# A change to a kernel

A Trainium2 kernel in raw Bass. Each change is traced through the code before it is run; then its result is given, and at the end why.

## The inputs

From the reference program:

~~~python
D_MODEL = 1024
BATCH = 1
SEQ = 128
DEPTH = 1
DEC_BATCH = 1
DEC_SEQ = 512
PAST_LEN = 128
GRID_W = 64
EPS = 1e-6
D_A = D_MODEL // 4
NH_A = 4
HD_A = D_A // NH_A
CHUNK = 128
D_B = D_MODEL // 2
HD_B = 64
NH_B = D_B // HD_B
NA_WIN_R = 8
NA_WIN_C = 16
ATTN_SCALE = HD_B ** -0.5
D_C = D_MODEL - D_A - D_B
SSM_CH = 16
SSM_G = D_C // SSM_CH
SSM_P = 64
DT_MIN = 0.001
DT_MAX = 0.1
D_IN = 2 * D_A + 3 * D_B + D_C
IN_SPLITS = (2 * D_A, 2 * D_A + D_B, 2 * D_A + 2 * D_B, 2 * D_A + 3 * D_B)
N_EXPERTS = 64
TOP_K = 8
N_EXP_GROUPS = 8
TOPK_GROUPS = 4
D_EXPERT = 256
D_SHARED = 256
ROUTE_SCALE = 2.5
MOE_BLOCK = 128
kernel_name = 'hybrid_prefix_diffusion_step'
~~~

The reference program's inputs, by name, type and shape:

~~~text
x_prompt: float32 [1, 128, 1024]
x_sample: float32 [1, 512, 1024]
cache_k: float32 [1, 1, 128, 8, 64]
cache_v: float32 [1, 1, 128, 8, 64]
state_ssm_re: float32 [1, 1, 2, 16, 64]
state_ssm_im: float32 [1, 1, 2, 16, 64]
c: float32 [1, 1024]
c_ctx: float32 [1024]
g_pre_mix: float32 [1, 1024]
g_post_mix: float32 [1, 1024]
g_pre_ffn: float32 [1, 1024]
g_post_ffn: float32 [1, 1024]
w_ada: float32 [1, 1024, 6144]
b_ada: float32 [1, 6144]
w_in: float32 [1, 1024, 2304]
w_out: float32 [1, 1024, 1024]
sgu_g: float32 [1, 256]
w_sp: float32 [1, 4, 128, 128]
b_sp: float32 [1, 4, 128]
rpb: float32 [1, 8, 15, 31]
ssm_a_re: float32 [1, 2, 16, 64]
ssm_a_im: float32 [1, 2, 16, 64]
ssm_log_dt: float32 [1, 2, 16]
ssm_b_re: float32 [1, 2, 16, 64, 16]
ssm_b_im: float32 [1, 2, 16, 64, 16]
ssm_c_re: float32 [1, 2, 16, 16, 64]
ssm_c_im: float32 [1, 2, 16, 16, 64]
ssm_d: float32 [1, 256]
w_glu: float32 [1, 256, 256]
b_glu: float32 [1, 256]
w_router: float32 [1, 1024, 64]
b_router: float32 [1, 64]
w_e_gate: float32 [1, 64, 1024, 256]
w_e_up: float32 [1, 64, 1024, 256]
w_e_down: float32 [1, 64, 256, 1024]
w_s_gate: float32 [1, 1024, 256]
w_s_up: float32 [1, 1024, 256]
w_s_down: float32 [1, 256, 1024]
~~~

## The kernel

This version passes the check below. Parts that the changes do not touch are left out, as marked.

~~~python
from contextlib import ExitStack
import numpy as np
import concourse.bass as bass
from concourse import mybir
F32 = mybir.dt.float32
BF16 = mybir.dt.bfloat16
I32 = mybir.dt.int32
ALU = mybir.AluOpType
ACT = mybir.ActivationFunctionType
AX = mybir.AxisListType
P = 128
D = 1024
KD = D // P
LAT, CTX = 512, 128
TOK = LAT + CTX
NT = TOK // P
CTX_T = NT - 1
D_A, D_B, D_C = 256, 512, 256
# ... lines 19 to 22 left out
WIN = 16
QC = P // GR
KC = 32
KC0 = [0, 8, 24, 32]
KEYS = GR * KC
KIND = [0, 1, 1, 2]
SHIFT = 16
BW = SHIFT + KC
# ... lines 31 to 35 left out
SL = CL + 1 + CC + 1
NR = SL - 1
NE, TOPK, NG, TOPG = 64, 8, 8, 4
# ... lines 39 to 61 left out
class Chain:
    def __init__(self, sem):
        self.sem, self.n = sem, 0
# ... lines 65 to 67 left out
    def __call__(self, ins):
        self.n += 1
        ins.then_inc(self.sem, 1)
        self.eng.wait_ge(self.sem, self.n)
def project(nc, k, a):
    bank, ring, hT, ident = k.bank, k.ring, k.hT, k.ident
    scope = ExitStack()
    sem = k.scoped_sem(scope)
    sb = k.scoped(scope)
    X = k.mixed_flat.rearrange("p (t n) -> p t n", t=NT)
# ... lines 78 to 84 left out
    ss, rms, rstd = (sb(n, [P, NT]) for n in ("ss", "rms", "rstd"))
# ... lines 86 to 109 left out
    junk = A[:, 2048:2048 + D]
# ... lines 111 to 149 left out
    at = {job: n for n, job in enumerate(jobs)}
# ... lines 151 to 153 left out
    before = {what: [w for w, z in loads if z == slot and use_of[w] == use_of[what] - 1] for what, slot in loads}
# ... lines 155 to 158 left out
    block = scope.enter_context(nc.Block())
    @block.sync
    def _(sp):
        for v, c in enumerate((a["c_ctx"].rearrange("(p k) -> p k", k=KD), a["c"][0].rearrange("(p k) -> p k", k=KD))):
# ... lines 163 to 170 left out
        for t in range(NT):
            sp.dma_start(X[:, t, :], x_src[t]).then_inc(x_in[t], 16)
        load("ada", 0)
        load("ada", 1)
        sp.dma_start(bT[:, :, :], a["b_ada"][0][0:2 * D].rearrange("(g p k) -> p g k", g=2, k=KD)).then_inc(bT_in, 16)
# ... lines 176 to 179 left out
        n_in = 0
        def s5_load(dst, src):
            nonlocal n_in
            n_in += 1
            sp.dma_start(dst, src).then_inc(s5_in, 16)
        for i, prm in enumerate((a["ssm_a_re"], a["ssm_a_im"])):
# ... lines 186 to 190 left out
        for tile, pair in ((bre_im, (a["ssm_b_re"], a["ssm_b_im"])), (bim_re, (a["ssm_b_im"], a["ssm_b_re"]))):
            for h, prm in enumerate(pair):
                s5_load(tile[:, h * NS * CH:(h + 1) * NS * CH], prm[0].rearrange("d g p c -> (d g) (p c)"))
        for i, (top, low) in enumerate(((a["ssm_c_re"], a["ssm_c_im"]), (a["ssm_c_im"], a["ssm_c_re"]))):
            for h, prm in enumerate((top, low)):
# ... lines 196 to 199 left out
        assert n_in == NS5
# ... lines 201 to 245 left out
    def _(pool):
        pl = k.pool_chain.on(pool)
        pool.memset(cS[:, :, :], 0.0).then_inc(cs_zero, 1)
        pl(pool.memset(ident[:, :], 0.0))
        pl(pool.affine_select(out=ident[:, :], in_=ident[:, :], compare_op=ALU.not_equal, fill=1.0,
# ... lines 251 to 275 left out
        def fetch(c):
            part = slice(512 * c, 512 * c + 512)
            pool.dma_start(brow[:, c % 2, :], a["b_ada"][0][part].partition_broadcast(2)).then_inc(row_in[c % 2], 16)
            if c // 2 in group_gain:
                half = slice((c % 2) * 512, (c % 2) * 512 + 512)
                pool.dma_start(grow[:, c % 2, :], group_gain[c // 2][0][half].partition_broadcast(2)).then_inc(row_in[c % 2], 16)
# ... lines 282 to 302 left out
    def _(act):
# ... lines 304 to 317 left out
        for t in range(NT):
# ... lines 319 to 321 left out
            act.activation(junk, X[:, t, :], ACT.Square, accum_out=ss[:, t:t + 1]).then_inc(sq_done, 1)
        act.wait_ge(sq_done, NT)
        act.activation(rms[:, :], ss[:, :], ACT.Sqrt, bias=k.eps[:, :], scale=1.0 / D).then_inc(rms_done, 1)
        for n, (kind, i) in enumerate(jobs):
# ... lines 326 to 352 left out
            elif kind in "qk":
                j, part = i
                dst = k.qT if kind == "q" else k.kT
                tok = slice(0, LAT) if part == 0 else slice(LAT, TOK)
# ... lines 357 to 365 left out
            elif kind == "v":
# ... lines 367 to 370 left out
                dst = vt[i % 2] if i < CTX_T else k.vctx
                act.activation(dst[:, :], src[:, :], ACT.Copy).then_inc(acc_taken, 1)
                act.wait_ge(acc_taken, n + 1)
                to = k.vD[i * P:(i + 1) * P, :] if i < CTX_T else k.outs["new_v"][0, 0].rearrange("s h d -> s (h d)")
# ... lines 375 to 382 left out
    def _(dve):
# ... lines 384 to 386 left out
        v(dve.reciprocal(rstd[:, :], rms[:, :]))
        for t in range(NT):
            ts(X[:, t, :], X[:, t, :], rstd[:, t:t + 1], None, ALU.mult).then_inc(xn_ready, 1)
        dve.wait_ge(mt_ready, 4)
        dve.wait_ge(bT_in, 32)
        both = [P, 2, KD, 2]
# ... lines 393 to 396 left out
        for vec, tok in ((1, slice(0, LAT)), (0, slice(LAT, TOK))):
# ... lines 398 to 407 left out
        early, late = (bank[z][:, lo:lo + n * GD].rearrange("p (c g) -> p g c", g=GD) for z, lo, n in b2_at)
# ... lines 409 to 423 left out
        for i, dst in enumerate((C1, C2)):
# ... lines 425 to 480 left out
        def matrix(powers_r, powers_i, m1, m2, op):
            for d in range(2):
                g = slice(d * G, (d + 1) * G)
                w = slice(d * G * P, (d + 1) * G * P)
# ... lines 485 to 493 left out
        for g in range(G):
            last = tt(Dg[:, g, :], dB[:, g * CH:(g + 1) * CH], ident[0:CH, 0:CH], ALU.mult)
# ... lines 496 to 509 left out
        for _ in range(3):
# ... lines 511 to 517 left out
        while n <= CL:
# ... lines 519 to 534 left out
        gate = slice(D_A, 2 * D_A)
        dve.wait_ge(acc_taken, at[("pa", NT - 1)] + 1)
        for t in range(NT):
            last = dve.bn_stats(stats[:, t, :], k.z[:, t, gate])
# ... lines 539 to 546 left out
        half = WIN // 2
        ts(m1, dd, float(half), None, ALU.is_lt)
        v(ts(m2, jj[:, :], float(WIN), None, ALU.is_lt))
        v(tt(m1, m1, m2, ALU.max))
        v(ts(m2, dd, float(-half), None, ALU.is_ge))
# ... lines 552 to 555 left out
        ts(m1, dd, float(half), None, ALU.is_ge)
        v(ts(m2, jj[:, :], float(WIN), None, ALU.is_ge))
        v(tt(m1, m1, m2, ALU.max))
        v(ts(m2, dd, float(WIN + half), None, ALU.is_lt))
# ... lines 560 to 563 left out
        for t in range(NT):
            last = ts(k.z[:, t, gate], k.z[:, t, gate], mv[:, t, 0:1], grstd[:, t:t + 1], ALU.subtract, ALU.mult)
        v(last)
        dve.wait_ge(s5_in, 16 * NS5)
        tt(k.z[:, :, gate], k.z[:, :, gate], k.sgu_b[:, :].unsqueeze(1).to_broadcast([P, NT, D_A]),
# ... lines 569 to 576 left out
    def _(pe):
# ... lines 578 to 583 left out
        def end(ins):
            nonlocal n_job
            ins.then_inc(acc_ready, 1)
# ... lines 587 to 590 left out
        def ada(c):
# ... lines 592 to 597 left out
            end(last)
        def turned_sum(c):
            pe.wait_ge(acc_taken, at[("ada", c)] + 1)
            g, lane = c // 2, slice(64 * (c % 2), 64 * (c % 2) + 64)
# ... lines 602 to 605 left out
        def mod(c):
            pe.wait_ge(acc_taken, at[("ada", c)] + 1)
            end(pe.matmul(begin("mod", c)[0:2, :], lhsT=sel4[:, :], rhs=pt[c % 2][:, :], start=True, stop=True))
# ... lines 609 to 611 left out
        for t in range(NT):
            pe.wait_ge(xn_ready, t + 1)
            for h in range(2):
                out = begin("xT", (t, h))
                for kk in range(4):
                    last = pe.transpose(out[:, kk * P:(kk + 1) * P], X[:, t, 4 * h + kk:D:KD], ident[:, :])
                end(last)
# ... lines 619 to 626 left out
        for t in range(NT):
            if t == 2:
                pe.wait_ge(s5_in, 16 * NS5)
                for i in range(2):
                    pe.transpose(bank[5][:, i * GD:(i + 1) * GD], aa[:, i, :], ident[0:GD, 0:GD])
                pe.transpose(bank[5][:, 2 * GD:3 * GD], h0s[:, :], ident[0:GD, 0:GD]).then_inc(s5_t, 1)
                for c in range(CH):
                    pe.transpose(bank[3][:, c * GD:(c + 1) * GD], bre_im[:, c:2 * NS * CH:CH], ident[0:GD, 0:GD])
                for c in range(CH):
                    z, lo, _ = b2_at[c >= B2_EARLY]
                    col = lo + (c if c < B2_EARLY else c - B2_EARLY) * GD
                    last = pe.transpose(bank[z][:, col:col + GD], bim_re[:, c:2 * NS * CH:CH], ident[0:GD, 0:GD])
                last.then_inc(b_t, 1)
                for i, out in enumerate((bank[6], bank[4])):
                    for q in range(4):
                        last = pe.transpose(out[:, q * P:(q + 1) * P], cc[i][:, q, :], ident[:, :])
                last.then_inc(c_t, 1)
            out = begin("pa", t)
            for kk in range(KD):
                if t in (0, CTX_T):
# ... lines 647 to 649 left out
            end(last)
# ... lines 651 to 657 left out
        def s5_kernels():
            pe.wait_ge(X_ready, 1)
            for n in range(GD // 4):
                if n >= 2:
                    pe.wait_ge(XT_taken, n - 1)
                for g in range(4):
                    last = pe.transpose(bank[3 + n % 2][:, g * P:(g + 1) * P], A[:, (4 * n + g) * P:(4 * n + g + 1) * P],
                                        ident[:, :])
                last.then_inc(XT_t, 1)
            pe.wait_ge(XT_taken, GD // 4)
            for g in range(G):
                col = slice(g * CH, (g + 1) * CH)
# ... lines 670 to 675 left out
        def columns(what, w, js):
            for j in js:
                for part, (lo, n) in enumerate(((0, LAT), (LAT, CTX))):
                    out = begin(what, (j, part))
                    for kk in range(KD):
                        last = pe.matmul(out[:, 0:n], lhsT=w[:, kk, j * P:(j + 1) * P], rhs=hT[:, kk, lo:lo + n],
                                         start=(kk == 0), stop=(kk == KD - 1))
                    end(last)
        def channels(w, s2):
# ... lines 685 to 689 left out
            end(last)
# ... lines 691 to 715 left out
        for j in range(4):
            last = pe.transpose(out[:, j * P:(j + 1) * P], k.kT[:, j, LAT:TOK], ident[:, :])
        end(last)
        for h in range(NH_A):
            last = pe.transpose(bank[7][:, h * P:(h + 1) * P], k.wsp[:, h, :], ident[:, :])
        last.then_inc(wsp_t, 1)
        w = weights("in", 3)
        for t in range(NT):
# ... lines 724 to 727 left out
            end(last)
# ... lines 729 to 739 left out
def attend(nc, k, a):
    bank, psum, ident = k.bank, k.psum, k.ident
    scope = ExitStack()
    sem = k.scoped_sem(scope)
    sb = k.scoped(scope)
    NKEY = KEYS + P
# ... lines 746 to 760 left out
    lanes = [slice(0, HD), slice(HD, P)]
    block = scope.enter_context(nc.Block())
    def keys(u):
        return P if units[u][1] is None else NKEY
    def both(u):
        return psum[:, 2 * (u % 2):2 * (u % 2) + 2, 0:keys(u)]
# ... lines 767 to 769 left out
    def _(sp):
        sp.dma_start(cks[:, :], a["cache_k"][0, 0].rearrange("l h d -> l (h d)")).then_inc(cache_in, 16)
        sp.dma_start(cvs[:, :], a["cache_v"][0, 0].rearrange("l h d -> l (h d)")).then_inc(cache_in, 16)
        for m in range(3):
            sp.dma_start(k.ring[MAT_RING[m]][:, :], k.matD[m]).then_inc(k.mats_in, 16)
        for s in range(Q):
            sp.dma_start(k.near[s * CH:(s + 1) * CH, :, :].rearrange("p g (t c) -> p g t c", c=CH),
                         k.lagD[:, :, Q - 1 - s:2 * Q - 1 - s, :]).then_inc(k.near_in, 16)
    @block.gpsimd
    def _(pool):
        for hp in range(NH // 2):
            if hp >= 2:
                pool.wait_ge(bias_used, 4 * (hp - 1))
            for x in range(2):
                rows = skew[:, 2 * hp + x, :].rearrange("p (r j) -> p r j", j=BW)
                for kind, off in enumerate((SHIFT, SHIFT - QC // 2, SHIFT - QC)):
                    ins = pool.tensor_tensor(bias[hp % 2][:, x, kind, :].rearrange("p (r j) -> p r j", j=KC),
                                             rows[:, :, off:off + KC],
                                             k.maskA[:, kind, :].unsqueeze(1).to_broadcast([P, GR, KC]), ALU.add)
            ins.then_inc(bias_ready, 1)
    @block.scalar
    def _(act):
        act.wait_ge(ck_t, 1)
        act.activation(ckT[:, :, :], bank[7].rearrange("p (h n) -> p h n", h=4), ACT.Copy).then_inc(ck_taken, 1)
        def exps(u):
            act.wait_ge(max_ready, u + 1)
            if u >= 2:
                act.wait_ge(t_ready, u - 1)
            for x in range(2):
                last = act.activation(prob[u % 2][:, x, 0:keys(u)], both(u)[:, x, :], ACT.Exp, bias=nmax[:, u % 2, x:x + 1],
                                      accum_out=psum_[:, u % 2, x:x + 1])
            last.then_inc(exp_ready, 1)
        def transposed(u):
            act.wait_ge(t_ready, u + 1)
            if u >= 2:
                act.wait_ge(o_ready, u - 1)
            act.activation(pT[u % 2][:, :, 0:keys(u)], psum[:, 4:6, 0:keys(u)], ACT.Copy).then_inc(pT_ready, 1)
        def gated(n):
            act.wait_ge(ya_t, n + 1)
            if n < 2:
                act.activation(k.mixedT[:, n, 0:LAT], bank[n], ACT.Copy).then_inc(ya_taken, 1)
            else:
                act.activation(k.mixedT[:, 0:2, LAT:TOK], bank[0][:, 0:2 * P].rearrange("p (c n) -> p c n", c=2),
                               ACT.Copy).then_inc(ya_taken, 1)
        exps(0)
        for u in range(NU):
            if u + 1 < NU:
                exps(u + 1)
            if u == NU - 1:
                gated(0)
                gated(1)
            transposed(u)
        gated(2)
    @block.vector
    def _(dve):
        v = k.dve_chain.on(dve)
        tt, cp = dve.tensor_tensor, dve.tensor_copy
        def top(u):
            hp, t = units[u]
            dve.wait_ge(s_ready, u + 1)
            s = both(u)
            if t is not None:
                dve.wait_ge(bias_ready, hp + 1)
                tt(s[:, :, 0:KEYS], s[:, :, 0:KEYS], bias[hp % 2][:, :, KIND[t], :], ALU.add).then_inc(bias_used, 1)
                dve.wait_ge(bias_used, 4 * hp + t + 1)
            dve.tensor_reduce(nmax[:, u % 2, :], s, axis=AX.X, op=ALU.max, negate=True).then_inc(max_ready, 1)
        def norm(u):
            dve.wait_ge(exp_ready, u + 1)
            v(dve.reciprocal(pinv[:, u % 2, :], psum_[:, u % 2, :]))
            p = prob[u % 2][:, :, 0:keys(u)]
            tt(p, p, pinv[:, u % 2, :].unsqueeze(2).to_broadcast([P, 2, keys(u)]), ALU.mult).then_inc(prob_ready, 1)
        def out(u):
            hp, t = units[u]
            dve.wait_ge(o_ready, u + 1)
            dst = k.mixedT[:, 2 + hp, :]
            dst = dst[:, LAT:TOK] if t is None else query_columns(dst[:, 0:LAT], t)
            src = bank[6 + u % 2][:, 0:P]
            cp(dst, src if t is None else src.rearrange("p (r c) -> p r c", c=QC)).then_inc(o_taken, 1)
        top(0)
        top(1)
        for u in range(NU):
            norm(u)
            if u + 2 < NU:
                top(u + 2)
            if u >= 2:
                out(u - 2)
        out(NU - 2)
        out(NU - 1)
    @block.tensor
    def _(pe):
        def scores(u):
# ... lines 861 to 864 left out
            spans = [(0, P)] if t is None else [(0, KEYS), (KEYS, NKEY)]
            for n, (lo, hi) in enumerate(spans):
                for x, lane in enumerate(lanes):
# ... lines 868 to 874 left out
                    last = pe.matmul(s[:, x, lo:hi], lhsT=q, rhs=kk, start=True, stop=True)
            last.then_inc(s_ready, 1)
        def turn(u):
# ... lines 878 to 880 left out
            for x in range(2):
                for n in range(keys(u) // P):
                    last = pe.transpose(bank[4 + x][:, n * P:(n + 1) * P], prob[u % 2][:, x, n * P:(n + 1) * P], ident[:, :])
            last.then_inc(t_ready, 1)
        def values(u):
# ... lines 886 to 892 left out
            for n, val in enumerate(vals):
                for x, lane in enumerate(lanes):
# ... lines 895 to 897 left out
        def gated(n):
            if n < 2:
                for t in range(4):
                    last = pe.transpose(bank[n][:, t * P:(t + 1) * P], k.z[:, t, n * P:(n + 1) * P], ident[:, :])
            else:
                for c in range(2):
                    last = pe.transpose(bank[0][:, c * P:(c + 1) * P], k.z[:, CTX_T, c * P:(c + 1) * P], ident[:, :])
# ... lines 905 to 908 left out
        for j in range(4):
            last = pe.transpose(bank[7][:, j * P:(j + 1) * P], cks[:, j * P:(j + 1) * P], ident[:, :])
        last.then_inc(ck_t, 1)
        pe.wait_ge(ck_taken, 1)
        for u in range(NU):
            if u + 2 < NU:
                scores(u + 2)
            if u == NU - 1:
                gated(0)
                gated(1)
# ... lines 919 to 922 left out
        gated(2)
# ... lines 924 to 926 left out
def scan(nc, k, a):
    bank, ident, ring = k.bank, k.ident, k.ring
    scope = ExitStack()
    sem = k.scoped_sem(scope)
    sb = k.scoped(scope)
# ... lines 932 to 951 left out
    block = scope.enter_context(nc.Block())
    DIRS = (1, 0)
    NM = 8
    def groups(m):
        d, n = DIRS[m // 4], m % 4
        return slice(d * G + 4 * n, d * G + 4 * n + 4)
    @block.sync
    def _(sp):
        sp.dma_start(cosT[:, :, :], k.rotD[0].rearrange("p (g i) -> p g i", i=SL)).then_inc(rot_in, 16)
        sp.dma_start(sinT[:, :, :], k.rotD[1].rearrange("p (g i) -> p g i", i=SL)).then_inc(rot_in, 16)
        sp.dma_start(wg[:, :, :], a["w_glu"][0].rearrange("(i p) n -> p i n", p=P)).then_inc(glu_in, 16)
        sp.dma_start(bg[:, :], a["b_glu"][0].rearrange("(o p) -> p o", p=P), allow_slow_non_contiguous=True).then_inc(glu_in, 16)
        w_out = a["w_out"][0].rearrange("(k p) n -> p k n", p=P)
        sp.dma_start(ring[0][:, :].rearrange("p (k n) -> p k n", k=KD), w_out[:, :, 0:512]).then_inc(k.wout_in[0], 16)
        sp.wait_ge(V_ready, NM)
        sp.dma_start(ring[3][:, :].rearrange("p (k n) -> p k n", k=KD), w_out[:, :, 512:1024]).then_inc(k.wout_in[1], 16)
        for n, d in enumerate(DIRS):
            sp.wait_ge(st_ready, n + 1)
            for part, dst in enumerate((k.outs["new_re"], k.outs["new_im"])):
                sp.dma_start(dst[0, 0, d], st[:, d, part, :]).then_inc(st_out, 16)
        sp.wait_ge(st_out, 64)
    @block.gpsimd
    def _(pool):
        for z in (Uf, Ub):
            pool.memset(z[:, :, 0:1], 0.0)
            last = pool.memset(z[:, :, CL + 1:CL + 2], 0.0)
        last.then_inc(u_zero, 1)
# ... lines 979 to 981 left out
    def _(act):
        act.wait_ge(u_zero, 1)
        for n, (z, g0, m) in enumerate(halves):
# ... lines 985 to 1018 left out
    def _(dve):
# ... lines 1020 to 1023 left out
        for lo, n in ((1, CL), (CL + 2, CC)):
            cp(decay[:, :, lo:lo + n], k.decay8[:, :].unsqueeze(2).to_broadcast([P, GD, n]))
# ... lines 1026 to 1032 left out
        for m in range(NM):
            i, n, gd, b = m // 4, m % 4, groups(m), 2 * (m % 2)
            dve.wait_ge(V_ready, m + 1)
            V, W = (bank[b + j][:, 0:4 * SL].rearrange("p (g i) -> p g i", i=SL) for j in range(2))
            out, other, h = vin[m % 2], turned[m % 2], H[m % 2]
            tt(out[:, :, :], V, cosT[:, gd, :], ALU.mult)
            tt(other[:, :, :], W, sinT[:, gd, :], ALU.mult).then_inc(V_taken, 1)
# ... lines 1040 to 1058 left out
    def _(pe):
        def channels(n):
# ... lines 1061 to 1063 left out
            for g in range(m):
                chan = k.pc[0:NC, g0 + g, :, :].rearrange("p s c -> p (s c)")
                out = bank[6 + n % 2][:, g * NC:(g + 1) * NC]
                if z == 0:
                    last = pe.transpose(out, chan, ident[0:NC, 0:NC])
# ... lines 1069 to 1071 left out
        def inputs(m):
# ... lines 1073 to 1078 left out
            for g in range(4):
                gd, u = d * G + 4 * n + g, src[:, 4 * n + g, :]
                col = slice(g * SL, (g + 1) * SL)
# ... lines 1082 to 1085 left out
        def outputs(m):
# ... lines 1087 to 1098 left out
            for g in range(4):
                gg = 4 * n + g
                gd, o = d * G + gg, out[0:NR, g * P:(g + 1) * P]
                w = slice(gd * P, (gd + 1) * P)
# ... lines 1103 to 1105 left out
        def end_states(i):
            if i:
                pe.wait_ge(st_ready, 1)
            for j, z in enumerate((cH[i], sH[i])):
                last = pe.transpose(bank[6][0:G, j * P:(j + 1) * P], z[:, :, SL - 1], ident[:, :])
            last.then_inc(fin_t, 1)
        def turn_back(n):
# ... lines 1113 to 1115 left out
            for t in range(4):
                last = pe.transpose(bank[n % 2][:, t * NR:(t + 1) * NR], y2[0:NR, t4 + t, h * P:(h + 1) * P],
                                    ident[0:NR, 0:NR])
# ... lines 1119 to 1152 left out
        for o in range(2):
            for i in range(2):
                pe.wait_ge(yT_taken, 2 * i + 2)
                for j, (lo, n) in enumerate(((0, LAT), (LAT, CTX))):
                    if o == 1 and i == 0 and j == 0:
                        pe.wait_ge(st_ready, 2)
                    last = pe.matmul(bank[2 + 4 * o + j][:, 0:n], lhsT=wg[:, i, o * P:(o + 1) * P], rhs=yT[:, i, lo:lo + n],
# ... lines 1160 to 1163 left out
def route(nc, k, a, scope, block):
    sem, bank, ident, ring, hT = k.sem, k.bank, k.ident, k.ring, k.hT
    sb = k.scoped(scope)
    gate_b, scale_b = k.gates
    shift_b = sb("shift2_b", [P, D])
    tmp = sb("tmp", [P, D])
    h2 = [sb(f"h2_{i}", [P, D]) for i in range(2)]
    ss, ssum, rms, rstd = (sb(n, [P, NT, 2]) for n in ("ss2", "ssum2", "rms2", "rstd2"))
# ... lines 1172 to 1197 left out
    after, word = sb("after", [P, NE]), sb("word", [P, U])
# ... lines 1199 to 1204 left out
        sem(n) for n in ("mix_ready", "mix_sq", "mix_sum", "mix_rms", "x1_ready", "x1_sq", "x1_rms"))
# ... lines 1206 to 1208 left out
        sem(n) for n in ("score_ready", "iotas4", "selb_ready", "pos_ready", "word_ready", "table_t"))
    sort_ready, sorted_ready, fresh_ready = sem("sort_ready"), sem("sorted_ready"), sem("fresh_ready")
    gu_ready, silu_ready, hid_ready, hid_t, hidT_ready, dn_ready, dn_taken = (
        sem(n) for n in ("sgu_ready", "ssilu_ready", "shid_ready", "shid_t", "shidT_ready", "sdn_ready", "sdn_taken"))
# ... lines 1213 to 1217 left out
    def _(sp):
        for tile, g in ((gate_b, 2), (shift_b, 3), (scale_b, 4)):
            sp.dma_start(tile[:, :], k.modD[1, g].partition_broadcast(P)).then_inc(b_in, 16)
        for t in range(NT):
            sp.dma_start(k.x1[:, t, :], x_src[t]).then_inc(x_in, 16)
        sp.dma_start(wr[:, :, :], a["w_router"][0].rearrange("(p k) e -> p k e", k=KD)).then_inc(wr_in, 16)
        sp.dma_start(br[:, :], a["b_router"][0].partition_broadcast(P)).then_inc(wr_in, 16)
        sp.dma_start(ring[2][:, 0:KD * F], a["w_s_gate"][0].rearrange("(p k) f -> p (k f)", k=KD)).then_inc(ws_in, 16)
        sp.dma_start(ring[2][:, KD * F:2 * KD * F], a["w_s_up"][0].rearrange("(p k) f -> p (k f)", k=KD)).then_inc(ws_in, 16)
        sp.dma_start(k.dn[2][:, :], a["w_s_down"][0].rearrange("(p k) n -> p (k n)", k=2)).then_inc(wsd_in, 16)
        load_gu(sp, k, a, 1, 1)
        load_down(sp, k, a, 1, 1)
        sp.wait_ge(mix_ready, NT)
        load_gu(sp, k, a, 0, 0)
        load_down(sp, k, a, 0, 0)
        load_gu(sp, k, a, 2, 2)
        load_down(sp, k, a, 2, 2)
    @block.gpsimd
    def _(pool):
# ... lines 1237 to 1263 left out
        iota(k.half[:, :], [[0, 1]], OFF, 0)
        pl(iota(k.slots[:, :], [[1, (MAXB + 1) * SB]], 0, 0))
        pl(pool.memset(k.half[SB:P, :], float(OFF + 1)))
        iota(k.ids[:, :, 0], [[2 * P, NT]], -OFF, 0)
        iota(k.ids[:, :, 1], [[0, NT]], 0, 2)
        iota(k.ids[:, :, 3], [[2 * TOPK * P, NT]], -OFF, 0)
        iota(k.ids[:, :, 4], [[0, NT]], 0, 2 * TOPK).then_inc(iotas, 1)
        for t in range(NT):
            if t == CTX_T:
                pool.wait_ge(h2_ready, CTX_T)
# ... lines 1274 to 1281 left out
    def shared_out(act, t):
# ... lines 1283 to 1287 left out
        for h in range(2):
            act.activation(k.accs[:, t, h * 512:(h + 1) * 512], bank[4 + h][:, :], ACT.Copy).then_inc(dn_taken, 1)
    @block.scalar
    def _(act):
        for t in range(NT):
            act.wait_ge(mix_ready, t + 1)
            for h in range(2):
                act.activation(tmp[:, h * 512:(h + 1) * 512], bank[2 * (t % 2) + h][:, :], ACT.Square,
                               accum_out=ss[:, t, h:h + 1]).then_inc(mix_sq, 1)
            act.wait_ge(mix_sum, t + 1)
            act.activation(rms[:, t, 0:1], ssum[:, t, 0:1], ACT.Sqrt, bias=k.eps[:, :], scale=1.0 / D).then_inc(mix_rms, 1)
            act.wait_ge(x1_ready, t + 1)
            act.activation(tmp[:, :], k.x1[:, t, :], ACT.Square, accum_out=ss2[:, t:t + 1]).then_inc(x1_sq, 1)
            act.wait_ge(x1_sq, t + 1)
            act.activation(rms[:, t, 1:2], ss2[:, t:t + 1], ACT.Sqrt, bias=k.eps[:, :], scale=1.0 / D).then_inc(x1_rms, 1)
            act.wait_ge(h2_t, t + 1)
            for h in range(2):
                act.activation(hT[:, 4 * h:4 * h + 4, t * P:(t + 1) * P],
                               bank[4 + h][:, :].rearrange("p (k n) -> p k n", k=4), ACT.Copy).then_inc(h2_taken, 1)
        act.wait_ge(logit_ready, NT)
        act.activation(scores[:, :, :], bank[6][:, 0:NT * NE].rearrange("p (t e) -> p t e", e=NE),
                       ACT.Sigmoid).then_inc(score_ready, 1)
        for t in range(NT):
            act.wait_ge(gu_ready, t + 1)
            if t:
                act.wait_ge(hid_ready, t)
            act.activation(sgate, bank[t % 2][:, 0:F], ACT.Silu).then_inc(silu_ready, 1)
            if t:
                shared_out(act, t - 1)
        shared_out(act, NT - 1)
    @block.vector
    def _(dve):
# ... lines 1320 to 1323 left out
        for t in range(NT):
            if t == CTX_T:
                dve.wait_ge(ctx_b, 48)
            x = k.x1[:, t, :]
            dve.wait_ge(mix_sq, 2 * t + 2)
            tt(ssum[:, t, 0:1], ss[:, t, 0:1], ss[:, t, 1:2], ALU.add).then_inc(mix_sum, 1)
            dve.wait_ge(mix_rms, t + 1)
            v(dve.reciprocal(rstd[:, t, 0:1], rms[:, t, 0:1]))
            for h in range(2):
                half = slice(h * 512, (h + 1) * 512)
                last = stt(tmp[:, half], bank[2 * (t % 2) + h][:, :], rstd[:, t, 0:1], gate_b[:, half], ALU.mult, ALU.mult)
# ... lines 1335 to 1337 left out
            v(dve.reciprocal(rstd[:, t, 1:2], rms[:, t, 1:2]))
# ... lines 1339 to 1342 left out
            v(stt(spread, x.rearrange("p (q k) -> p q k", k=KD), rstd[:, t, 1:2],
# ... lines 1344 to 1366 left out
        v(dve.tensor_reduce(rank[:, :, :], cmp1[:, :, :, :], axis=AX.X, op=ALU.add))
# ... lines 1368 to 1381 left out
        v(dve.tensor_reduce(wsum[:, :], wts[:, :, :], axis=AX.X, op=ALU.add))
# ... lines 1383 to 1392 left out
        v(dve.tensor_reduce(rank_e[:, :], above[:, :], axis=AX.X, op=ALU.add))
# ... lines 1394 to 1406 left out
        dve.tensor_reduce(longest[:, :], fin[:, :], axis=AX.X, op=ALU.max)
# ... lines 1408 to 1416 left out
        v(dve.tensor_reduce(word[:, :], live[:, :].rearrange("p (u n) -> p u n", u=U), axis=AX.X, op=ALU.add))
# ... lines 1418 to 1436 left out
    def _(pe):
# ... lines 1438 to 1447 left out
        def turn(t):
# ... lines 1449 to 1451 left out
            for kk in range(KD):
                last = pe.transpose(bank[4 + kk // 4][:, (kk % 4) * P:(kk % 4 + 1) * P], h2[t % 2][:, kk * P:(kk + 1) * P], ident[:, :])
# ... lines 1454 to 1481 left out
        def rest(t):
# ... lines 1483 to 1485 left out
            for kk in range(2):
                last = pe.transpose(bank[2][:, kk * P:(kk + 1) * P], hid[t % 2][:, kk:F:2], ident[:, :])
# ... lines 1488 to 1513 left out
        def table():
            pe.wait_ge(word_ready, 1)
            for u in range(U):
                last = pe.transpose(bank[3][0:1, u * P:(u + 1) * P], word[:, u:u + 1], ident[:, :])
# ... lines 1518 to 1532 left out
def load_gu(sp, k, a, e, u):
    for h, w in enumerate((a["w_e_gate"][0], a["w_e_up"][0])):
        dst = k.ring[RING[u]][:, h * KD * F:(h + 1) * KD * F]
        if isinstance(e, int):
            ins = sp.dma_start(dst, w[e].rearrange("(p k) n -> p (k n)", k=KD))
        else:
            ins = sp.dma_start(dst, w[bass.ds(e, 1)].rearrange("o (p k) n -> p (o k n)", k=KD), cond=e > 0)
        ins.then_inc(k.gu_in[u], 16)
def load_down(sp, k, a, e, u):
    w, dst = a["w_e_down"][0], k.dn[RING[u]].rearrange("p (k n) -> p k n", k=2)
    if isinstance(e, int):
        ins = sp.dma_start(dst, w[e].rearrange("(k p) n -> p k n", k=2))
    else:
        ins = sp.dma_start(dst, w[bass.ds(e, 1)].rearrange("o (k p) n -> p (o k) n", k=2), cond=e > 0)
    ins.then_inc(k.dn_in[u], 16)
def experts(nc, k, a, scope, block):
    sem, bank, ident = k.sem, k.bank, k.ident
    sb = k.scoped(scope)
# ... lines 1551 to 1565 left out
        sem(n) for n in ("hot_ready", "ids_ready", "found_ready", "toks_ready", "late_ready"))
# ... lines 1567 to 1569 left out
        sem(n) for n in ("gu_ready", "silu_ready", "hid_ready", "hid_t", "hidT_ready"))
# ... lines 1571 to 1573 left out
    def look(eng, field, it, u, top):
        at = slice(u * P + it, u * P + it + 1) if isinstance(it, int) else bass.ds(it + u * P, 1)
# ... lines 1576 to 1578 left out
    def first(it):
# ... lines 1580 to 1591 left out
    def _(sp):
        sp.wait_ge(k.shared_up, NT)
        load_gu(sp, k, a, 3, 3)
        sp.wait_ge(k.shared_down, NT)
        load_down(sp, k, a, 3, 3)
        sp.wait_ge(k.table_ready, 1)
        def next_gate_up(it, u):
            e = look(sp, 2, it, u, NE - 1)
            sp.wait_ge(gu_ready, it * U + u + 1)
            load_gu(sp, k, a, e, u)
        def next_down(it, u):
            e = look(sp, 2, it, u, NE - 1)
            sp.wait_ge(dn_ready, it * U + u + 1)
            load_down(sp, k, a, e, u)
        middle = rounds(sp)
        for u in range(U):
            next_gate_up(0, u)
            if u:
                next_down(0, u - 1)
        with sp.Fori(1, middle + 1) as it:
            for u in range(U):
                next_gate_up(it, u)
                next_down(*((it, u - 1) if u else (it - 1, U - 1)))
        next_down(middle, U - 1)
        for i, vec in enumerate((1, 0)):
            sp.dma_start(k.gates[i][:, :], k.modD[vec, 5].partition_broadcast(P)).then_inc(k.gate_in, 16)
        for u in range(U):
            sp.wait_ge(k.gu_in[u], middle * 32 + 64)
            sp.sem_inc(waited, 1)
            sp.wait_ge(k.dn_in[u], middle * 16 + 32)
            sp.sem_inc(waited, 1)
    @block.gpsimd
    def _(pool):
        def gather(it, u):
            i = it * U + u
            pool.wait_ge(toks_ready, i + 1)
            if not first(it):
                pool.wait_ge(xg_t, i - U + 1)
            pool.sem_inc(waited, 1)
            pool.indirect_dma_start(out=xg[u], out_offset=None, in_=k.h2D, bounds_check=2 * TOK - 1, oob_is_err=False,
                                    in_offset=bass.IndirectOffsetOnAxis(ap=toks[u][:, 0:1], axis=0)).then_inc(gathered[u], 16)
        for u in range(U):
            gather(0, u)
        pool.wait_ge(k.table_ready, 1)
        gather(1, 0)
        def body(it, u, final=False):
            if not final:
                gather(*ahead(it, u, U + 1))
            pool.wait_ge(yo_ready, it * U + u + 1)
            pool.wait_ge(late_ready, it * U + u + 1)
            pool.sem_inc(waited, 1)
            pool.indirect_dma_start(out=k.yD, out_offset=bass.IndirectOffsetOnAxis(ap=dest[u][:, 0:1], axis=0),
                                    in_=yo[u], in_offset=None, bounds_check=2 * TOPK * TOK - 1,
                                    oob_is_err=False).then_inc(added[u], 16)
        n = every_round(pool, body)
        for u in range(U):
            pool.wait_ge(added[u], n * 16)
            pool.sem_inc(waited, 1)
        pool.wait_ge(gathered[0], n * 16 + 16)
        pool.sem_inc(waited, 1)
    @block.scalar
    def _(act):
        def turned(it, u):
            act.wait_ge(xg_t, it * U + u + 1)
            act.activation(xT[u % 2], bank[2][:, :], ACT.Copy).then_inc(xT_ready, 1)
        act.wait_ge(k.shared_out, 2 * NT)
        turned(0, 0)
        turned(0, 1)
        act.wait_ge(k.table_ready, 1)
        def body(it, u, final=False):
            i, par = it * U + u, u % 2
            act.wait_ge(gu_ready, i + 1)
            act.activation(sgate[par], bank[par][:, 0:FH], ACT.Silu).then_inc(silu_ready, 1)
            if not (final and u + 2 >= U):
                turned(*ahead(it, u, 2))
            act.wait_ge(late_ready, i + 1)
            act.wait_ge(dn_ready, i + 1)
            act.activation(yo[u], bank[4 + par][:, :], ACT.Copy, scale=gain[u][:, :]).then_inc(yo_ready, 1)
        every_round(act, body)
    @block.vector
    def _(dve):
        def onehot(it, u):
            i, par = it * U + u, u % 2
            e, b = look(dve, 0, it, u, NE - 1), look(dve, 1, it, u, SB * MAXB)
            if not (first(it) and u < 2):
# ... lines 1677 to 1682 left out
        def tokens(it, u):
# ... lines 1684 to 1686 left out
            dve.tensor_reduce(f[:, :], bank[6][:, 0:9].rearrange("p (x n) -> p x n", n=3), axis=AX.X, op=ALU.add).then_inc(found_ready, 1)
            dve.wait_ge(found_ready, i + 1)
            dve.tensor_scalar(toks[u][:, :], f[:, 0:1], k.half[:, :], None, ALU.add)
            dve.tensor_copy(kept[u][:, :], f[:, 1:3]).then_inc(toks_ready, 1)
        def late(it, u):
            i = it * U + u
            dve.wait_ge(toks_ready, i + 1)
            if not first(it):
                dve.wait_ge(added[u], it * 16)
            dve.tensor_scalar(dest[u][:, :], kept[u][:, 0:1], k.half[:, :], None, ALU.add)
# ... lines 1697 to 1725 left out
        every_round(dve, body)
    @block.tensor
    def _(pe):
        def ids(it, u):
            i, par = it * U + u, u % 2
            pe.wait_ge(hot_ready, i + 1)
            if not (first(it) and u == 0):
                pe.wait_ge(toks_ready, i)
            for t in range(NT):
                for h in range(2):
                    last = pe.matmul(bank[6][h * SB:(h + 1) * SB, 0:9], lhsT=hot[par][:, t, :], rhs=info[par][:, t, :],
                                     start=(t == 0), stop=(t == NT - 1))
            last.then_inc(ids_ready, 1)
        def turn(it, u):
            i = it * U + u
            pe.wait_ge(gathered[u], it * 16 + 16)
            if not (first(it) and u == 0):
                pe.wait_ge(xT_ready, i)
            for j in range(4):
                last = pe.transpose(bank[2][:, j * P:(j + 1) * P], xg[u][:, j * P:(j + 1) * P], ident[:, :])
            last.then_inc(xg_t, 1)
        def gate_up(it, u):
            i, par = it * U + u, u % 2
            pe.wait_ge(k.gu_in[u], it * 32 + 32)
            pe.wait_ge(xT_ready, i + 1)
            if not (first(it) and u < 2):
                pe.wait_ge(hid_ready, i - 1)
            w = k.ring[RING[u]].rearrange("p (x k f) -> p k x f", x=2, k=KD)
            for kk in range(KD):
                lhsT = xT[par][:, (kk % 4) * P + (kk // 4) * SB:(kk % 4) * P + (kk // 4 + 1) * SB]
                for h in range(2):
                    last = pe.matmul(bank[par][h * SB:(h + 1) * SB, 0:F].rearrange("p (x f) -> p x f", x=2), lhsT=lhsT,
                                     rhs=w[:, kk, :, h * FH:(h + 1) * FH],
                                     start=(kk == 0), stop=(kk == KD - 1))
            last.then_inc(gu_ready, 1)
        def body(it, u, final=False):
            i, par = it * U + u, u % 2
            if not (final and u + 1 >= U):
                gate_up(*ahead(it, u, 1))
            pe.wait_ge(hid_ready, i + 1)
            pe.sem_inc(waited, 1)
            pe.transpose(bank[7][:, 0:P], hid[par], ident[:, :]).then_inc(hid_t, 1)
            if not (final and u + 2 >= U):
                turn(*ahead(it, u, 2))
            if not final:
                ids(*ahead(it, u, U + 1))
            pe.wait_ge(k.dn_in[u], it * 16 + 16)
            pe.wait_ge(hidT_ready, i + 1)
            if not (first(it) and u < 2):
                pe.wait_ge(yo_ready, i - 1)
            down = k.dn[RING[u]]
            for kk in range(2):
                for h in range(2):
                    last = pe.matmul(bank[4 + par][h * SB:(h + 1) * SB, :], lhsT=hidT[par][:, kk, :],
                                     rhs=down[:, kk * D + h * 512:kk * D + (h + 1) * 512], start=(kk == 0), stop=(kk == 1))
            last.then_inc(dn_ready, 1)
        ids(0, 0)
        k.rest(NT - 2)
        ids(0, 1)
        k.rest(NT - 1)
        turn(0, 0)
        ids(0, 2)
        gate_up(0, 0)
        turn(0, 1)
        ids(0, 3)
        ids(1, 0)
        pe.wait_ge(k.table_ready, 1)
        every_round(pe, body)
def combine(nc, k, a):
    scope = ExitStack()
    sb = k.scoped(scope)
    gate = k.gates
    bank, ident = k.bank, k.ident
    rings = k.rings[:, :, :].rearrange("p u n -> p (u n)")
# ... lines 1800 to 1826 stand in the diff
    def _(pe):
# ... lines 1828 to 1839 stand in the diff
        for t in range(NT):
# ... lines 1841 to 1850 stand in the diff
    def _(dve):
# ... lines 1852 to 1885 stand in the diff
         "sgu_g", "w_sp", "b_sp", "rpb", "ssm_a_re", "ssm_a_im", "ssm_log_dt", "ssm_b_re", "ssm_b_im",
         "ssm_c_re", "ssm_c_im", "ssm_d", "w_glu", "b_glu", "w_router", "b_router",
         "w_e_gate", "w_e_up", "w_e_down", "w_s_gate", "w_s_up", "w_s_down"]
OUTS = [("y_p", (1, CTX, D)), ("y_s", (1, LAT, D)), ("new_k", (1, 1, CTX, NH, HD)), ("new_v", (1, 1, CTX, NH, HD)),
        ("new_re", (1, 1, 2, G, NS)), ("new_im", (1, 1, 2, G, NS))]
def build(nc, ins, outs):
    ctx = ExitStack()
    with ctx:
        def sem(name):
            return ctx.enter_context(nc.semaphore(name))
        def scoped(stack):
            def sb(name, shape, dt=F32):
                return stack.enter_context(nc.sbuf_tensor(name, shape, dt))
            return sb
        def dram(name, shape):
            return nc.dram_tensor(name, shape, F32, kind="Internal").ap()
        k = Shared()
        k.outs = outs
        k.sem, k.scoped = sem, scoped
        local = []
        def scoped_sem(stack):
            def new(name):
                s = stack.enter_context(nc.semaphore(name))
                local.append(s.num)
                return s
            return new
        def clear_sems():
            nums = sorted(local)
            assert nums == list(range(nums[0], nums[-1] + 1))
            with nc.Block() as block:
                @block.sync
                def _(sp):
                    sp.sem_clear(range(nums[0], nums[-1] + 1))
            local.clear()
        k.scoped_sem, k.clear_sems = scoped_sem, clear_sems
        k.psum = ctx.enter_context(nc.psum_tensor("banks", [P, 8, 512], F32))
        k.bank = [k.psum[:, i, :] for i in range(8)]
        k.modD = dram("modD", [2, 6, D])
        k.vD = dram("vD", [LAT, D_B])
        k.lagD = dram("lagD", [CH, G, 2 * Q - 1, CH])
        k.matD = dram("matD", [3, P, GD * P])
        k.rotD = dram("rotD", [2, P, GD * SL])
        k.skewD = dram("skewD", [QC, NH, 15, BW])
        k.h2D = dram("h2D", [2 * TOK, 512])
        k.yD = dram("yD", [2 * TOPK * TOK, 512])
        k.pool_chain, k.act_chain, k.dve_chain = (Chain(sem(n)) for n in ("pool_chain", "act_chain", "dve_chain"))
        k.consts = sem("consts")
        k.mats_in, k.near_in, k.skew_in, k.v_in = sem("mats_in"), sem("near_in"), sem("skew_in"), sem("v_in")
        k.wout_in = [sem(f"wout_in{i}") for i in range(2)]
        k.gu_in = [sem(f"gu_in{i}") for i in range(U)]
        k.dn_in = [sem(f"dn_in{i}") for i in range(U)]
        soft = ["rpb_in", "skew_out"] + [f"{n}{i}" for n in ("row_in", "mod_stored") for i in range(2)]
        k.soft = {name: sem(name) for name in soft}
        k.gate_in, k.out_sent = sem("gate_in"), sem("out_sent")
        sb = scoped(ctx)
        k.ident, k.flip, k.flip80, k.eps = sb("ident", [P, P]), sb("flip", [P, NR]), sb("flip80", [P, NC]), sb("eps", [P, 1])
        k.h0, k.decay8 = sb("h0", [P, GD]), sb("decay8", [P, GD])
        k.hT = sb("hT", [P, KD, TOK])
        k.near = k.hT[:, :, :].rearrange("p k n -> p (k n)")[:, 3 * TOK:3 * TOK + G * P].rearrange("p (g n) -> p g n", g=G)
        k.rings = sb("rings", [P, U, 2 * KD * F])
        k.ring = [k.rings[:, i, :] for i in range(U)]
        k.Vw = k.ring[0].rearrange("p (t h d) -> p t h d", t=4, h=2)
        k.mixedT = sb("mixedT", [P, KD, TOK])
        k.mixed_flat = k.mixedT[:, :, :].rearrange("p k n -> p (k n)")
        k.accs = k.mixed_flat.rearrange("p (t n) -> p t n", t=NT)
        early = ExitStack()
        sb = scoped(early)
        k.pc = sb("pc", [P, G, Q, CH])
        mid = ExitStack()
        sb = scoped(mid)
        k.z = sb("z", [P, NT, 2 * D_A])
        k.qT, k.kT = sb("qT", [P, 4, TOK]), sb("kT", [P, 4, TOK])
        k.vctx = sb("vctx", [P, D_B])
        k.sgu_b, k.wsp = sb("sgu_b", [P, D_A]), sb("wsp", [P, NH_A, P])
        k.maskA, k.skew = sb("maskA", [P, 3, KC]), sb("skew", [P, NH, GR * BW])
        a = ins
# ... lines 1962 to 1966 left out
        sb = scoped(ctx)
        k.x1 = sb("x1", [P, NT, D])
        k.downs = sb("downs", [P, U, 2 * D])
        k.dn = [k.downs[:, i, :] for i in range(U)]
        k.gates = [sb(f"gates{i}", [P, D]) for i in range(2)]
# ... lines 1972 to 1975 left out
        k.half = sb("half", [P, 1])
        moe = ExitStack()
        block = moe.enter_context(nc.Block())
# ... lines 1979 to 1982 left out
def kernel(**inputs):
# ... lines 1984 to 1987 left out
    ins = {n: nc.dram_tensor(n, x.shape, mybir.dt.from_np(x.dtype), kind="ExternalInput").ap() for n, x in arrays.items()}
    outs = {n: nc.dram_tensor(n, shape, F32, kind="ExternalOutput").ap() for n, shape in OUTS}
    build(nc, ins, outs)
    result = run_bass_kernel_spmd(nc, [arrays], core_ids=[0]).results[0]
    return tuple(result[n] for n, _ in OUTS)
~~~

## The check

Each version is built for the chip and then run in the instruction-level simulator with its race detector on. The run must end, and the outputs must be finite and agree with the reference within bounds. A version can fail by a data race, a semaphore race, a deadlock, NaN or inf, wrong values, a read of memory that it has not written, or a refusal by the build. The simulator fills memory that was never written with NaN and refuses most reads of bytes that still belong to an earlier tile.

## Change 1, to the kernel above

~~~diff
--- before.py
+++ after.py
@@ -1800,27 +1800,33 @@
     W = TOPK * D
     stage = [rings[:, 0:W], rings[:, W:2 * W], k.downs[:, :, :].rearrange("p u n -> p (u n)")]
     NS_ = len(stage)
-    sums = [sb(f"sums{i}", [P, 512]) for i in range(2)]
-    sq = sb("sq", [P, 512])
+    DV = 384
+    DP = D - DV
+    sums = [sb(f"sums{i}", [P, DV]) for i in range(2)]
+    gated = [sb(f"gated{i}", [P, D]) for i in range(2)]
+    sq = sb("sq", [P, DP])
     ss, total, rms, rstd = sb("ss4", [P, NT, 2]), *(sb(n, [P, NT]) for n in ("total", "rms3", "rstd3"))
     gate_in, out_sent = k.gate_in, k.out_sent
-    parts_in = [[k.sem(f"parts_in{t}_{j}") for j in range(2)] for t in range(NT)]
-    summed, right_ready, left_ready, sums_sq, total_ready, rms_ready, scaled, out_v, out_p = (
-        k.sem(n) for n in ("summed", "right_ready", "left_ready", "sums_sq", "total_ready", "rms_ready", "scaled", "out_v", "out_p"))
+    pieces = [[(0, 4), (4, 8)]] * (NT - 1) + [[(0, 4), (4, 6), (6, 8)]]
+    parts_in = [[k.sem(f"parts_in{t}_{j}") for j in range(len(pieces[t]))] for t in range(NT)]
+    summed, right_ready, left_ready, sums_sq, total_ready, rms_ready, scaled, out_ready = (
+        k.sem(n) for n in ("summed", "right_ready", "left_ready", "sums_sq", "total_ready", "rms_ready", "scaled", "out_ready"))
     block = scope.enter_context(nc.Block())
     dst = [k.outs["y_s"][0][t * P:(t + 1) * P, :] for t in range(4)] + [k.outs["y_p"][0]]
     rows = k.yD.rearrange("(p r) n -> p (r n)", r=2 * TOPK)
+    def right(t):
+        return k.psum[:, 2 * (t % 2):2 * (t % 2) + 2, :].rearrange("p b n -> p (b n)")[:, 0:DP]
     @block.sync
     def _(sp):
         for t in range(NT):
             if t >= NS_:
                 sp.wait_ge(summed, t - NS_ + 1)
                 sp.wait_ge(right_ready, t - NS_ + 1)
-            for j in range(2):
-                half = slice(j * W // 2, (j + 1) * W // 2)
-                sp.dma_start(stage[t % NS_][:, half], rows[t * P:(t + 1) * P, half]).then_inc(parts_in[t][j], 16)
-        for t in range(NT):
-            sp.wait_ge(out_p if t % 2 else out_v, t // 2 + 1)
+            for j, (lo, hi) in enumerate(pieces[t]):
+                cols = slice(lo * D, hi * D)
+                sp.dma_start(stage[t % NS_][:, cols], rows[t * P:(t + 1) * P, cols]).then_inc(parts_in[t][j], 16)
+        for t in range(NT):
+            sp.wait_ge(out_ready, t + 1)
             sp.dma_start(dst[t], k.accs[:, t, :]).then_inc(out_sent, 16)
         sp.wait_ge(out_sent, 16 * NT)
     @block.tensor
@@ -1828,12 +1834,16 @@
         for t in range(NT):
             if t >= 2:
                 pe.wait_ge(scaled, t - 1)
-            pe.matmul(bank[t % 2][:, :], lhsT=ident[:, :], rhs=k.accs[:, t, 512:D], start=True, stop=False)
-            for j in range(TOPK):
-                if j % (TOPK // 2) == 0:
-                    pe.wait_ge(parts_in[t][j // (TOPK // 2)], 16)
-                last = pe.matmul(bank[t % 2][:, :], lhsT=ident[:, :], rhs=stage[t % NS_][:, j * D + 512:(j + 1) * D],
-                                 start=False, stop=(j == TOPK - 1))
+                pe.wait_ge(sums_sq, 2 * (t - 1))
+            spans = [(2 * (t % 2), DV, DV + 512), (2 * (t % 2) + 1, DV + 512, D)]
+            for b, lo, hi in spans:
+                pe.matmul(bank[b][:, 0:hi - lo], lhsT=ident[:, :], rhs=k.accs[:, t, lo:hi], start=True, stop=False)
+            for piece, (first, end) in enumerate(pieces[t]):
+                pe.wait_ge(parts_in[t][piece], 16)
+                for j in range(first, end):
+                    for b, lo, hi in spans:
+                        last = pe.matmul(bank[b][:, 0:hi - lo], lhsT=ident[:, :], rhs=stage[t % NS_][:, j * D + lo:j * D + hi],
+                                         start=False, stop=(j == TOPK - 1))
             last.then_inc(right_ready, 1)
     @block.scalar
     def _(act):
@@ -1841,10 +1851,10 @@
             act.wait_ge(left_ready, t + 1)
             if t:
                 act.wait_ge(sums_sq, 2 * t)
-            act.activation(sq[:, :], k.accs[:, t, 0:512], ACT.Square, accum_out=ss[:, t, 0:1]).then_inc(sums_sq, 1)
+            act.activation(sq[:, 0:DV], k.accs[:, t, 0:DV], ACT.Square, accum_out=ss[:, t, 0:1]).then_inc(sums_sq, 1)
             act.wait_ge(right_ready, t + 1)
             act.wait_ge(sums_sq, 2 * t + 1)
-            act.activation(sq[:, :], bank[t % 2][:, :], ACT.Square, accum_out=ss[:, t, 1:2]).then_inc(sums_sq, 1)
+            act.activation(sq[:, :], right(t), ACT.Square, accum_out=ss[:, t, 1:2]).then_inc(sums_sq, 1)
             act.wait_ge(total_ready, t + 1)
             act.activation(rms[:, t:t + 1], total[:, t:t + 1], ACT.Sqrt, bias=k.eps[:, :], scale=1.0 / D).then_inc(rms_ready, 1)
     @block.vector
@@ -1852,34 +1862,38 @@
         v = k.dve_chain.on(dve)
         dve.wait_ge(gate_in, 32)
         def left(t):
-            for j in range(2):
-                dve.wait_ge(parts_in[t][j], 16)
-            parts = stage[t % NS_].rearrange("p (j n) -> p n j", j=TOPK)[:, 0:512, :]
-            dve.tensor_reduce(sums[t % 2][:, :], parts, axis=AX.X, op=ALU.add).then_inc(summed, 1)
-            dve.wait_ge(summed, t + 1)
-            dve.tensor_tensor(k.accs[:, t, 0:512], k.accs[:, t, 0:512], sums[t % 2][:, :], ALU.add).then_inc(left_ready, 1)
+            acc = k.accs[:, t, 0:DV]
+            rows_of = stage[t % NS_].rearrange("p (j n) -> p n j", j=TOPK)
+            groups = pieces[t] if t in (0, NT - 1) else [(0, TOPK)]
+            n_in = 0
+            for first, end in groups:
+                while n_in < len(pieces[t]) and pieces[t][n_in][1] <= end:
+                    dve.wait_ge(parts_in[t][n_in], 16)
+                    n_in += 1
+                ins = dve.tensor_reduce(sums[t % 2][:, :], rows_of[:, 0:DV, first:end], axis=AX.X, op=ALU.add)
+                v(ins)
+                ins = dve.tensor_tensor(acc, acc, sums[t % 2][:, :], ALU.add)
+                if end < TOPK:
+                    v(ins)
+            ins.then_inc(left_ready, 1)
+            dve.wait_ge(left_ready, t + 1)
+            dve.tensor_tensor(gated[t % 2][:, 0:DV], acc, gate[t == CTX_T][:, 0:DV], ALU.mult).then_inc(summed, 1)
         def finish(t):
             dve.wait_ge(sums_sq, 2 * t + 2)
             dve.tensor_tensor(total[:, t:t + 1], ss[:, t, 0:1], ss[:, t, 1:2], ALU.add).then_inc(total_ready, 1)
+            dve.tensor_tensor(gated[t % 2][:, DV:D], right(t), gate[t == CTX_T][:, DV:D], ALU.mult).then_inc(scaled, 1)
             dve.wait_ge(rms_ready, t + 1)
             v(dve.reciprocal(rstd[:, t:t + 1], rms[:, t:t + 1]))
-            g = gate[t == CTX_T]
-            dve.scalar_tensor_tensor(k.accs[:, t, 0:512], k.accs[:, t, 0:512], rstd[:, t:t + 1], g[:, 0:512], ALU.mult, ALU.mult)
-            dve.scalar_tensor_tensor(k.accs[:, t, 512:D], bank[t % 2][:, :], rstd[:, t:t + 1], g[:, 512:D],
-                                     ALU.mult, ALU.mult).then_inc(scaled, 1)
-            if t % 2 == 0:
-                dve.wait_ge(scaled, t + 1)
-                dve.tensor_tensor(k.accs[:, t, :], k.accs[:, t, :], k.x1[:, t, :], ALU.add).then_inc(out_v, 1)
+            dve.wait_ge(scaled, t + 1)
+            dve.scalar_tensor_tensor(k.accs[:, t, :], gated[t % 2][:, :], rstd[:, t:t + 1], k.x1[:, t, :],
+                                     ALU.mult, ALU.add).then_inc(out_ready, 1)
         left(0)
         for t in range(NT):
-            if t + 1 < NT:
+            if t + 1 < NT - 1:
                 left(t + 1)
             finish(t)
-    @block.gpsimd
-    def _(pool):
-        for t in range(1, NT, 2):
-            pool.wait_ge(scaled, t + 1)
-            pool.tensor_tensor(k.accs[:, t, :], k.accs[:, t, :], k.x1[:, t, :], ALU.add).then_inc(out_p, 1)
+            if t + 1 == NT - 1:
+                left(t + 1)
     scope.close()
 NAMES = ["x_prompt", "x_sample", "cache_k", "cache_v", "state_ssm_re", "state_ssm_im", "c", "c_ctx",
          "g_pre_mix", "g_post_mix", "g_pre_ffn", "g_post_ffn", "w_ada", "b_ada", "w_in", "w_out",
~~~

### Trace

1. Hunks in order.
 - Set-up: `DV = 384`, `DP = 640`; `sums` shrinks to [P,384], `gated` (2 × [P,1024]) is new, `sq` becomes [P,640]. `pieces` gives the last tile three loads. `out_ready` replaces `out_v` and `out_p`. `right(t)` views banks 2(t%2) and 2(t%2)+1.
 - sync: loads per piece, outputs on `out_ready`.
 - PE: two spans per tile, banks 0,1 or 2,3, with an extra wait on `sums_sq`.
 - ACT: squares over 384 and 640 columns.
 - DVE: `left` in groups, gate multiply into `gated`, one fused final instruction; the last `left` moves after `finish(3)`.
 - gpsimd: the block is removed.

2. Shapes and space. Spans are (b,384,896) of width 512 and (b+1,896,1024) of width 128, so each matmul stays in one bank. `right(t)` flattens [P,2,512] and takes 640 columns: all of bank b and 128 of bank b+1, the columns just written. The step within a partition is contiguous across banks, and a single read over several PSUM banks is permitted on trn2, as the Trainium skill's advanced details state. New bytes: 3072 + 8192 + 2560 = 13824 against 4096 + 2048 = 6144, a growth of 7680 per partition. The large lasting tensors are hT 20480, rings 65536, mixedT 20480, x1 20480, downs 32768 and gates 8192, together 167936 of about 212992. The small tensors in left-out lines prevent an exact total, but some 45000 bytes remain for them and these 13824. Semaphores: 11 + 8 = 19, formerly 10 + 9 = 19.

3. Loads. Tiles 0 to 3 load columns 0:4096 and 4096:8192; tile 4 loads 0:4096, 4096:6144 and 6144:8192. Each has its own semaphore reaching 16, so no two transfers share a count. Tile 3 reuses stage 0 after `summed` ≥ 1 and `right_ready` ≥ 1; tile 4 reuses stage 1 after 2 and 2. `summed` is now raised by the gate multiply. Does it still cover the stage read? That multiply follows `dve.wait_ge(left_ready, t + 1)`, itself after the last reduce was awaited by `v(ins)`. It covers it, only later than before.

4. PE run. t=0: start=True into banks 0 and 1 from accs columns 384:1024, then wait piece 0, j=0..3 for both banks, wait piece 1, j=4..7. Each bank gets one start, so neither group clears the other's written-bits. `last` is the bank b+1 matmul of j=7. Can its increment precede the bank b result? The Trainium skill's TensorE page says matmuls complete in program order, so `right_ready` covers both. t=1 uses banks 2 and 3 freely. t=2 returns to banks 0 and 1 after `scaled` ≥ 1 and `sums_sq` ≥ 2: DVE's read and both ACT squares of tile 0 are over. t=4 waits for 3 and 6, both from tile 2. Meanwhile readers of tile t-1 use the other pair of banks.

5. ACT against DVE on one bank. ACT reads `right(t)` and raises `sums_sq` to 2t+2. DVE starts `finish(t)` with `dve.wait_ge(sums_sq, 2 * t + 2)`, so its PSUM read comes after. The two squares both write `sq`, separated by the wait on 2t+1; the next tile's by 2t. Only ACT increments `sums_sq`, so no other increment can meet these waits.

6. DVE `left`. t=0: group (0,4) meets `pieces[0][0][1] = 4 <= 4` and waits part 0; the second bound, 8, does not qualify. It reduces [P,384,4] into sums[0], `v`, adds to acc, `v`. Group (4,8) waits part 1, reduces, `v`, adds. The last add carries `left_ready`, once. t=2: group (0,8) consumes both waits in the while loop. t=4: three groups with ends 4, 6, 8 take parts 0, 1, 2. Every reduce-to-add and add-to-add dependency has a wait. No instruction gets two increments: the adds passed to `v` are those with `end < TOPK`.

7. `gated[t % 2]`, the new buffer. Who writes each column before the read in the final instruction? Columns 0:384 come from `left(t)`, with `summed`; columns 384:1024 from `finish(t)`, with `scaled`. DVE waits `scaled` ≥ t+1 but never `summed`. Is 0:384 stale? Its write precedes the `scaled` multiply on the same strict FIFO engine, with awaited instructions between: for tile 0, `left(1)`'s chain; for tile 4, the later multiply whose completion is awaited. Completion of a later vector instruction stands for the earlier ones in the printed passing pattern `ts(m1, ...)`, `v(ts(m2, ...))`, `v(tt(m1, m1, m2, ...))`. The skill also states that one intervening DVE op removes the stale read. Both facts point the same way.

8. Reuse of `gated`. `left(2)` overwrites gated[0] 0:384 after `finish(0)`'s final read. Both are on DVE, and before the overwrite stand the reduce with its `v` wait and the `left_ready` wait, from instructions issued after that read. `finish(2)` overwrites 384:1024 later still. The read is drained long before.

9. accs. The final instruction writes all 1024 columns of tile t. Other readers are PE (384:1024) and ACT (0:384). `sums_sq` 2t+2 comes after ACT awaited `right_ready` t+1 and after ACT's own read, so both are ordered. DVE's add in `left` touches 0:384 while PE reads 384 onward: disjoint. ACT reads 0:384 beside DVE's gate multiply, which only reads it.

10. Arithmetic and operands. The final result is (gated · rstd) + x1, where gated = (accs + sum) · gate: the old (acc · rstd · gate) + x1 reordered. The squares cover 384 + 640 = 1024 columns. The gate multiply on `right(t)` has one PSUM input and one SBUF input; other inputs all start at partition 0. `reciprocal` is awaited by `v`, so the scalar operand is fresh. Everything is fp32. `gate_in` ≥ 32 is still awaited before `left(0)`.

11. Removed gpsimd block. Its wait on `scaled` and its `out_p` go with it; DVE now makes every output and raises `out_ready` to 5. sync waits for t+1 before each store, and finally `out_sent` 80. Nothing else reads `out_p` or `out_v`.

12. Progress. DVE order: left0, left1, fin0, left2, fin1, left3, fin2, fin3, left4, fin4. left3 needs `summed` 1 and `right_ready` 1, both earlier. fin3 needs PE tile 3, which needs `scaled` 2 and `sums_sq` 4, from fin1 and ACT tile 1. left4 needs `summed` 2 and `right_ready` 2. ACT tile 4 waits for left4, which waits on nothing of tile 4 but its loads. There is no cycle.

13. Weighing. No fault was found. The riskiest new access is the final read of gated columns 0:384 without a wait on `summed`; `dve.wait_ge(scaled, t + 1)`, on a later DVE instruction, closes it. What remains is space, and names in left-out lines, neither giving a reason for failure. The forecast is a pass.

Verdict before the run: it passes the check (chance of passing: 90 in 100).

### Result

The version passed the check. It also gave the right result on a Trainium2 chip.

## Why change 1 passed

A near version failed with a data race:

~~~text
PsumBankConflict: PSUM bank conflict (core 0): DVE READ(banks) and the earlier Activation READ(banks) both use PSUM bank 0, partitions 0-31, and nothing orders them: the earlier instruction is Activation instruction #584 and engine DVE is only synchronized with Activation instructions through #582.
Prior Instruction I-6282 : ACT Activation wait:S[sums_sq]>=1 out=[dt.float32@sq_set:[[640, 128], [1, 640]], dt.float32@ss4_set+1:[[10, 128], [1, 1]]] in=[dt.float32@banks_set:[[4096, 128], [1, 640]], 0, 1, 0] func=ActivationFunctionType.Square  update:S[sums_sq]++1
[cut]
~~~

From that version to this one:

~~~diff
--- before.py
+++ after.py
@@ -1880,8 +1880,7 @@
             dve.tensor_tensor(gated[t % 2][:, 0:DV], acc, gate[t == CTX_T][:, 0:DV], ALU.mult).then_inc(summed, 1)
         def finish(t):
-            dve.wait_ge(right_ready, t + 1)
-            dve.tensor_tensor(gated[t % 2][:, DV:D], right(t), gate[t == CTX_T][:, DV:D], ALU.mult).then_inc(scaled, 1)
             dve.wait_ge(sums_sq, 2 * t + 2)
             dve.tensor_tensor(total[:, t:t + 1], ss[:, t, 0:1], ss[:, t, 1:2], ALU.add).then_inc(total_ready, 1)
+            dve.tensor_tensor(gated[t % 2][:, DV:D], right(t), gate[t == CTX_T][:, DV:D], ALU.mult).then_inc(scaled, 1)
             dve.wait_ge(rms_ready, t + 1)
             v(dve.reciprocal(rstd[:, t:t + 1], rms[:, t:t + 1]))
~~~

The easiest place to break was the two readers of one PSUM tile. ACT squares `right(t)` and DVE multiplies `right(t)` by the gate. PE's `right_ready` orders them after the matmuls but not against each other.

In this version `finish(t)` opens with `dve.wait_ge(sums_sq, 2 * t + 2)`. Only ACT raises `sums_sq`, twice per tile, so the second square has finished before DVE reads the banks. The kernel before the change had the same wait ahead of its own PSUM read.

The near version waited only on `right_ready`, then multiplied, and took the `sums_sq` wait afterwards. Its message names that pair: the DVE read and the Activation read of bank 0, partitions 0-31, ACT instruction #584, with DVE synchronized only through #582. The printed instruction waits `sums_sq` >= 1 and reads 640 columns, so it is the second square of tile 0.

The rule comes from the message and from the Trainium skill's PSUM page: two engines on one bank and quadrant conflict, read against read included.

PE's return to a bank pair is held by `scaled` and by `pe.wait_ge(sums_sq, 2 * (t - 1))`: 1 and 2 for tile 2, 3 and 6 for tile 4.

The trace in hindsight. The forecast was right. Step 5 decided it: it placed the DVE read of `right(t)` after both ACT squares through the wait on 2t+2, which the near version took only after the multiply, and that order caused its conflict. Step 4 closed the reuse of the banks. The recount agrees: 19 semaphores before and after, 13824 against 6144 bytes, and the order with left4 after fin3. The pass settles the doubt about space in the left-out lines (step 2), and in the simulator the read of `gated` without a wait on `summed` (step 7). The reported correct chip run shows no harm there either. Step 13 called that `gated` read the riskiest new access, while the near failure lay in the PSUM pair of step 5.

To carry over. When a change moves or adds a VectorE read of a PSUM tile that ScalarE also reads, check that the later of the two is ordered after the other's completion, here by VectorE's wait on ScalarE's `sums_sq`; a wait on the semaphore of the matmul that filled the tile does not by itself order its two readers.
